# A change to a kernel

A Trainium2 kernel in Tile for eight cores. Each change is traced through the code before it is run; then its result is given, and at the end why.

## The inputs

From the reference program:

~~~python
D_MODEL = 1024
BATCH = 1
SEQ = 512
DEPTH = 1
HEAD_DIM = 64
SSD_HEADS = 16
SSD_GROUPS = 2
SSD_STATE = 128
SSD_CONV = 4
SSD_CHUNK = 128
SSD_WIDTH = SSD_HEADS * HEAD_DIM
SSD_BC_WIDTH = SSD_GROUPS * SSD_STATE
SSD_XBC_WIDTH = SSD_WIDTH + 2 * SSD_BC_WIDTH
FOX_HEADS = 16
FOX_WIDTH = FOX_HEADS * HEAD_DIM
Q_BLOCK = 128
MIX_WIDTH = SSD_WIDTH + FOX_WIDTH
D_FF = 2816
FFN_CONV = 3
NORM_EPS = 1e-6
Z_END = SSD_WIDTH
XBC_END = Z_END + SSD_XBC_WIDTH
DT_END = XBC_END + SSD_HEADS
Q_END = DT_END + FOX_WIDTH
K_END = Q_END + FOX_WIDTH
V_END = K_END + FOX_WIDTH
IN_COLS = V_END + FOX_HEADS
kernel_name = 'hybrid_ssd_fox_convffn_layer'
_drawn_inputs = setup_float32
def setup_float32(seed: int = 0) -> dict:
    key = jax.random.key(0)
    ks = jax.random.split(key, 20)
    L = DEPTH
    def nrm(k, shape, scale):
        return jax.random.normal(k, shape, jnp.float32) * scale
    def gain(k, n):
        return 1.0 + 0.02 * jax.random.normal(k, (L, n), jnp.float32)
    dt = jnp.exp(jax.random.uniform(ks[5], (L, SSD_HEADS), jnp.float32, math.log(1e-3), math.log(1e-1)))
    dt_bias = dt + jnp.log(-jnp.expm1(-dt))
    return {
        'x': nrm(ks[0], (BATCH, SEQ, D_MODEL), 1.0),
        'norm_mix_w': gain(ks[1], D_MODEL),
        'w_in': nrm(ks[2], (L, D_MODEL, IN_COLS), D_MODEL ** -0.5),
        'ssd_conv_w': nrm(ks[3], (L, SSD_CONV, SSD_XBC_WIDTH), SSD_CONV ** -0.5),
        'ssd_conv_b': nrm(ks[4], (L, SSD_XBC_WIDTH), 0.02),
        'ssd_dt_bias': dt_bias,
        'ssd_a_log': jnp.log(jax.random.uniform(ks[6], (L, SSD_HEADS), jnp.float32, 1.0, 16.0)),
        'ssd_d': 1.0 + 0.1 * jax.random.normal(ks[7], (L, SSD_HEADS), jnp.float32),
        'ssd_norm_w': gain(ks[8], SSD_WIDTH),
        'fox_f_bias': jax.random.uniform(ks[9], (L, FOX_HEADS), jnp.float32, 2.0, 5.0),
        'fox_q_norm_w': gain(ks[10], HEAD_DIM),
        'fox_k_norm_w': gain(ks[11], HEAD_DIM),
        'w_out': nrm(ks[12], (L, MIX_WIDTH, D_MODEL), MIX_WIDTH ** -0.5),
        'norm_ffn_w': gain(ks[13], D_MODEL),
        'w_up': nrm(ks[14], (L, D_MODEL, 2 * D_FF), D_MODEL ** -0.5),
        'ffn_conv_w': nrm(ks[15], (L, FFN_CONV, 2 * D_FF), FFN_CONV ** -0.5),
        'ffn_conv_b': nrm(ks[16], (L, 2 * D_FF), 0.02),
        'w_down': nrm(ks[17], (L, D_FF, D_MODEL), D_FF ** -0.5),
    }
def setup_float32(seed=0):
    import zlib
    import numpy as np
    out = dict(_drawn_inputs(seed))
    spreads = {}
    factors = {'norm_mix_w': 2.676,
     'ssd_conv_b': 3.407,
     'ssd_norm_w': 4.867,
     'fox_q_norm_w': 8.0,
     'fox_k_norm_w': 8.0,
     'norm_ffn_w': 4.27,
     'ffn_conv_b': 4.466,
     'ssd_d': 22.612}
    for name, (base, spread) in spreads.items():
        noise = np.random.default_rng([zlib.crc32(name.encode()), seed]).standard_normal(out[name].shape)
        drawn = base * np.exp(spread * noise) if base else spread * noise
        out[name] = jnp.asarray(drawn.astype(out[name].dtype))
    for name, factor in factors.items():
        out[name] = (out[name] * factor).astype(out[name].dtype)
    return out
def setup_inputs():
    return {k: jnp.asarray(v).astype(jnp.bfloat16) for k, v in setup_float32(0).items()}
~~~

## The kernel

This version passes the check below. Parts that the changes do not touch are left out, as marked.

~~~python
import concourse.bass as bass
import concourse.tile as tile
from concourse import mybir
BF = mybir.dt.bfloat16
F32 = mybir.dt.float32
F16 = mybir.dt.float16
ALU = mybir.AluOpType
ACT = mybir.ActivationFunctionType
AX = mybir.AxisListType
EPS = 1e-6
ALL = ("core_a", "core_b", "hbm")
PROJ = {"z": 0, "x": 1024, "q": 2576, "k": 3600, "v": 4624}
# ... lines 13 to 22 left out
def kernel(tc, ins, outs):
    nc = tc.nc
    G = [list(range(8))]
    sy, ve, sc, gp, pe = nc.sync, nc.vector, nc.scalar, nc.gpsimd, nc.tensor
    sb = tc.sbuf_pool(name="sb", bufs=1)
    psp = tc.psum_pool(name="ps", bufs=8)
    wk = tc.sbuf_pool(name="wk", bufs=2)
    wk3 = tc.sbuf_pool(name="wk3", bufs=4)
    with sb as sb, psp as psp, wk as wk, wk3 as wk3:
        def T(shape, dt, name, tag=None):
            return sb.tile(shape, dt, name=name, tag=tag or name)
        def PS(shape=(128, 512), dt=F32):
            return psp.tile(list(shape), dt, name="ps", tag="ps")
# ... lines 36 to 41 left out
        x_in = ins["x"][0]
        xs = T([128, 4, 1024], BF, "xs", "big0")
        for i in range(4):
            sy.dma_start(out=xs[:, i, :], in_=x_in[i * 128:(i + 1) * 128, :])
        nc.scalar.preload_act_table_set("natural_log_exp_and_others")
        pid = sy.partition_id()
        grp = pid // 4
        win = ins["w_in"][0]
        stgA = T([8, 128], BF, "stgA")
        stg = T([14, 128], BF, "stg")
        sc.dma_start(out=stgA[:], in_=ins["norm_mix_w"][0].rearrange("(k p) -> k p", p=128))
        small = T([128, 8], BF, "small")
        sc.dma_start(out=small[:, 0:2], in_=ins["ssd_dt_bias"][0].partition_broadcast(128))
        sc.dma_start(out=small[:, 2:4], in_=ins["fox_f_bias"][0].partition_broadcast(128))
        sc.dma_start(out=small[:, 4:6], in_=ins["ssd_a_log"][0].partition_broadcast(128))
        ident = T([128, 128], BF, "ident")
        gp.memset(ident[:], 1.0)
        gp.affine_select(out=ident[:], in_=ident[:], compare_op=ALU.is_equal, fill=0.0, base=0, pattern=[[-1, 128]], channel_multiplier=1)
        idh = T([128, 128], F16, "idh")
        gp.tensor_copy(out=idh[:], in_=ident[:])
        epsT = T([128, 1], F32, "epsT")
        gp.memset(epsT[:], EPS)
        gp.dma_start(out=small[:, 6:8], in_=ins["ssd_d"][0].partition_broadcast(128))
        for n, nm in ((12, "fox_q_norm_w"), (13, "fox_k_norm_w")):
            gp.dma_start(out=stg[n:n + 1, :].rearrange("a (h c) -> a h c", h=2), in_=ins[nm][0:1, :].unsqueeze(1).broadcast_to([1, 2, 64]))
        gp.dma_start(out=stg[0:8, :], in_=ins["ssd_norm_w"][0].rearrange("(k p) -> k p", p=128))
        gp.dma_start(out=stg[8:12, :], in_=ins["norm_ffn_w"][0].rearrange("(k p) -> k p", p=128))
        def wcols(col, n):
            return win[:, bass.ds(col, n)].rearrange("(k p) c -> p k c", p=128)
        wv = T([128, 8, 132], BF, "wv")
        sy.dma_start(out=wv[:, :, 0:128], in_=wcols(pid * 128 + 4624, 128))
        sy.dma_start(out=wv[:, :, 128:130], in_=wcols(pid * 2 + 2560, 2))
        sy.dma_start(out=wv[:, :, 130:132], in_=wcols(pid * 2 + 5648, 2))
        wt = {}
        def loadw(nm, col, n=128):
            wt[nm] = T([128, 8, n], BF, "w" + nm)
            sy.dma_start(out=wt[nm][:], in_=wcols(col, n))
        stc = T([8, 2, 128], BF, "stc")
        gp.memset(stc[:], 0.0)
# ... lines 81 to 93 stand in the diff
        for u in range(2):
            sy.dma_start(out=stf[4 * u:4 * u + 3, :], in_=ins["ffn_conv_w"][0][:, bass.ds(pid * 352 + u * 2816, 352)])
            sy.dma_start(out=stf[4 * u + 3:4 * u + 4, :], in_=ins["ffn_conv_b"][:, bass.ds(pid * 352 + u * 2816, 352)])
        wo = T([128, 16, 512], BF, "wo")
        for i in range(2):
            sy.dma_start(out=wo[:, i * 8:(i + 1) * 8, :], in_=ins["w_out"][0][i * 1024:(i + 1) * 1024, :].rearrange("(k p) c -> p k c", p=128))
        blk = pid // 2
        half = pid % 2
# ... lines 102 to 114 stand in the diff
                sy.dma_start(out=w[:], in_=ins["w_down"][0].rearrange("(r q) c -> q r c", q=352)[o:o + m])
        idf = T([128, 128], F32, "idf")
        gp.tensor_copy(out=idf[:], in_=ident[:])
        oneT = T([128, 1], F32, "oneT")
        gp.memset(oneT[:], 1.0)
        dAt = T([128, 4, 128], F32, "dAt")
        gp.memset(dAt[:], 0.0)
        ones_sc = T([128, 512], F32, "ones_sc")
        gp.memset(ones_sc[:], 1.0)
        onesr = T([128, 512], BF, "onesr")
        gp.memset(onesr[:], 1.0)
        def lnexp(out, in_, tmp, bias, scale=1.0):
            sc.activation(out=tmp, in_=in_, func=ACT.Ln, bias=bias, scale=scale)
            sc.activation(out=out, in_=tmp, func=ACT.Exp, scale=-0.5)
        mcol = T([128, 128], BF, "mcol")
        gp.memset(mcol[:], 0.0)
        gp.affine_select(out=mcol[:], in_=mcol[:], compare_op=ALU.is_ge, fill=-1e30, base=0, pattern=[[1, 128]], channel_multiplier=-1)
        selc = T([128, 4], F32, "selc")
        gp.tensor_tensor(out=selc[:], in0=idf[:, 0:4], in1=idf[:, 64:68], op=ALU.add)
        gp.tensor_tensor(out=selc[:], in0=selc[:], in1=idf[:, 96:100], op=ALU.add)
        gp.tensor_scalar(out=selc[:, 2:4], in0=selc[:, 2:4], scalar1=-1.0, scalar2=0.0, op0=ALU.mult, op1=ALU.add)
        sel = T([128, 4, 128], BF, "sel")
        gp.tensor_copy(out=sel[:], in_=selc[:].unsqueeze(2).broadcast_to([128, 4, 128]))
        blk64 = T([128, 128], BF, "blk64")
        gp.memset(blk64[:], 0.0)
        gp.memset(blk64[0:64, 0:64], 1.0 / 64)
        gp.memset(blk64[64:128, 64:128], 1.0 / 64)
        mrow = T([128, 128], BF, "mrow")
        gp.memset(mrow[:], 0.0)
        gp.affine_select(out=mrow[:], in_=mrow[:], compare_op=ALU.is_ge, fill=-1e30, base=0, pattern=[[-1, 128]], channel_multiplier=1)
        onesb = T([128, 128], BF, "onesb")
        gp.memset(onesb[:], 1.0)
        ones512 = T([128, 128], BF, "ones512")
        gp.memset(ones512[:], 1.0 / 512)
        MS = tc.manual_schedule(engines={mybir.EngineType.PE, mybir.EngineType.Activation, mybir.EngineType.DVE, mybir.EngineType.SP})
        with MS:
            hT = T([128, 8, 512], F16, "hT")
            ss = T([128, 4], F32, "ss")
            xn = T([128, 4, 1024], F16, "xn", "big1")
            rstd = T([128, 4], F32, "rstd")
            lns = T([128, 4], F32, "lns")
            tps = [PS((128, 2, 512), F16) for _ in range(4)]
            coef = T([128, 4], F32, "coef")
            ve.memset(coef[:, 2:4], -1.0)
            smf = T([128, 8], F32, "smf")
            pA = T([128, 8], F32, "pA")
            def sumsq(i):
                sq = wk.tile([128, 1024], BF, name="sqx", tag="sqx")
                if i % 2 == 0:
                    sc.activation(out=sq[:], in_=xs[:, i, :], func=ACT.Square, accum_out=ss[:, i:i + 1])
                else:
                    ve.scalar_tensor_tensor(out=sq[:], in0=xs[:, i, :], scalar=1.0, in1=xs[:, i, :], op0=ALU.mult, op1=ALU.mult, accum_out=ss[:, i:i + 1])
            def rs(i):
                lnexp(rstd[:, i:i + 1], ss[:, i:i + 1], lns[:, i:i + 1], epsT[:], 1.0 / 1024)
            def norm_t(i):
                ve.tensor_scalar(out=xn[:, i, :], in0=xs[:, i, :], scalar1=rstd[:, i:i + 1], scalar2=None, op0=ALU.mult)
                for k in range(8):
                    pe.transpose(tps[k // 2][:, k % 2, i * 128:(i + 1) * 128], xn[:, i, k * 128:(k + 1) * 128], idh[:])
            def evac(k, lo, hi, on_dve):
                if on_dve:
                    ve.tensor_scalar(out=hT[:, k, lo:hi], in0=tps[k // 2][:, k % 2, lo:hi], scalar1=pA[:, k:k + 1], scalar2=None, op0=ALU.mult)
                else:
                    sc.activation(out=hT[:, k, lo:hi], in_=tps[k // 2][:, k % 2, lo:hi], func=ACT.Copy, scale=pA[:, k:k + 1])
            keep_warm(10)
            sumsq(1)
            sumsq(0)
            rs(0)
            norm_t(0)
            keep_warm(1)
            rs(1)
            sumsq(3)
            sumsq(2)
            norm_t(1)
            keep_warm(2, 256)
            pst = PS((128, 8), BF)
            pe.transpose(pst[:], stgA[:], ident[0:8, 0:8])
            ve.tensor_copy(out=pA[:], in_=pst[:])
            rs(2)
            rs(3)
            norm_t(2)
            norm_t(3)
            keep_warm(1)
            ve.tensor_copy(out=smf[:], in_=small[:])
# ... lines 198 to 203 stand in the diff
            for k in range(8):
                for i in range(4):
# ... lines 206 to 323 stand in the diff
            ve.scalar_tensor_tensor(out=au[:], in0=u4f, scalar=-1.0, in1=u4f, op0=ALU.mult, op1=ALU.max)
            eu = T([128, 16], F32, "eu")
            sc.activation(out=eu[:], in_=au[:], func=ACT.Exp, scale=-1.0)
            sc.activation(out=eu[:], in_=eu[:], func=ACT.Ln, bias=oneT[:])
            ve.tensor_scalar(out=coef[:, 0:2], in0=coef[:, 0:2], scalar1=-1.0, scalar2=None, op0=ALU.mult)
            sp = T([128, 4, 4], F32, "sp")
# ... lines 330 to 524 stand in the diff
            gsq = wk.tile([128, 8, 128], BF, name="gsq", tag="sqx")
            ve.tensor_tensor(out=gsq[:], in0=ssdR[:], in1=ssdR[:], op=ALU.mult)
            gpz = PS((128, 2, 128))
            for g in range(2):
                for r in range(4):
                    pe.matmul(gpz[:, g, :], lhsT=ones512[:], rhs=gsq[:, 4 * g + r, :], start=(r == 0), stop=(r == 3))
            gl = T([128, 2, 128], F32, "gl")
            gr = T([128, 2, 128], BF, "gr")
            lnexp(gr[:], gpz[:], gl[:], epsT[:])
            ssdN = T([128, 8, 128], BF, "ssdN")
            for g in range(2):
                ve.tensor_tensor(out=ssdN[:, 4 * g:4 * g + 4, :], in0=ssdR[:, 4 * g:4 * g + 4, :], in1=gr[:, g, :].unsqueeze(1).broadcast_to([128, 4, 128]), op=ALU.mult)
            keep_warm(3)
            x1f = T([128, 4, 128], F32, "x1f")
            pay = T([128, 4, 128], BF, "pay")
            xsq = T([128, 4, 128], BF, "xsq")
            xga = T([128, 2, 8, 2, 128], BF, "xga", "big1")
            xg = [xga[:, n] for n in range(2)]
            po = [PS((128, 2, 128)) for _ in range(2)]
            ssl = T([128, 128], F32, "ssl")
            def ag(n):
                with tc.collective(replica_groups=G, shared_outs=[xg[n]], sems=1, stream=f"c{n}") as cc:
                    inc = cc.remote_dma_broadcast_einops(xg[n].rearrange("p r t f -> p r (t f)"), pay[:, 2 * n:2 * n + 2, :].rearrange("p t f -> p (t f)"), remote_sem=cc.sems[0], repeat="R p f -> S p R f")
                    cc.wait_inc(cc.sems[0], inc, acquire=[xg[n]])
            for n in range(2):
                for t in (2 * n, 2 * n + 1):
                    cs = slice(t * 128, (t + 1) * 128)
                    pe.matmul(po[n][:, t % 2, :], lhsT=xown[:, cs], rhs=ident[:], start=(t % 2 == 0), stop=False)
# ... lines 553 to 556 left out
                for t in (2 * n, 2 * n + 1):
                    cs = slice(t * 128, (t + 1) * 128)
                    for k in range(8):
                        pe.matmul(po[n][:, t % 2, :], lhsT=wo[:, 8 + k, cs], rhs=foxR[:, k, :], start=False, stop=(k == 7 and t % 2 == 1))
                ve.tensor_tensor(out=pay[:, 2 * n:2 * n + 2, :], in0=po[n][:], in1=pS[:, 8 + 2 * n:10 + 2 * n].unsqueeze(2).broadcast_to([128, 2, 128]), op=ALU.mult)
                sc.activation(out=xsq[:, 2 * n:2 * n + 2, :], in_=po[n][:], func=ACT.Square)
# ... lines 563 to 565 left out
            p = PS((128, 128))
            for t in range(4):
                pe.matmul(p[:], lhsT=onesb[:], rhs=xsq[:, t, :], start=(t == 0), stop=(t == 3))
            sc.copy(out=ssl[:], in_=p[:])
            ssR = T([128, 8, 128], F32, "ssR")
            with tc.collective(replica_groups=G, shared_outs=[ssR[:]], sems=1, stream="d") as cc:
                inc = cc.remote_dma_broadcast_einops(ssR[:], ssl[:], remote_sem=cc.sems[0], repeat="R p f -> S p R f")
                cc.wait_inc(cc.sems[0], inc, acquire=[ssR[:]])
# ... lines 574 to 577 left out
            p = PS()
            for t in range(4):
                pe.transpose(p[:, t * 128:(t + 1) * 128], x1f[:, t, :], idf[:])
# ... lines 581 to 584 left out
            ve.tensor_tensor(out=rF[:], in0=ssv[:, :, 0, :], in1=ssv[:, :, 1, :], op=ALU.add)
            lnF = wk.tile([128, 512], F32, name="lnF", tag="f2k")
            rFf = rF[:].rearrange("p a b -> p (a b)")
            lnexp(rFf, rFf, lnF[:], epsT[:], 1.0 / 1024)
            nc.scalar.preload_act_table_set("silu_and_others")
# ... lines 590 to 592 left out
            def up_mm(i, u, n):
                o, m = HS[i]
                if n == 0:
                    up[i, u] = PS()
                for q in range(4):
                    h, t = q // 2, q % 2
                    pe.matmul(up[i, u][0:m, :], lhsT=wup[u][:, h * 4 + n * 2 + t, o:o + m], rhs=xgv[n][:, :, h, t, :], start=(n == 0 and q == 0), stop=(n == 1 and q == 3))
            hps = {}
            def up_ev(i, u):
                o, m = HS[i]
                hp = wk3.tile([128, 514], BF, name="hp", tag="hp")
                gp.memset(hp[:, 0:2], 0.0)
                ve.tensor_tensor(out=hp[0:m, 2:514], in0=up[i, u][0:m, :], in1=rFf[0:m, :], op=ALU.mult)
# ... lines 606 to 608 left out
            def up_conv(i, u):
                o, m = HS[i]
                if u == 0 or i == 2:
                    p2 = PS()
# ... lines 613 to 618 left out
                else:
# ... lines 620 to 633 left out
                    with tc.collective(replica_groups=G, shared_outs=[aR[:]], sems=1, stream=f"e{i}") as cc:
                        inc = cc.remote_dma_broadcast_einops(aR[:], aS[:].rearrange("p a b c -> p (a b) c"), remote_sem=cc.sems[0], rearrange="R P S F -> S P R F")
                        cc.wait_inc(cc.sems[0], inc, acquire=[aR[:]])
# ... lines 637 to 668 left out
            for c in range(2):
                down(2, c)
                ve.tensor_tensor(out=yb[c][:], in0=D[c][:], in1=x1r[:, c * 256:(c + 1) * 256], op=ALU.add)
                with tc.collective(replica_groups=G, shared_outs=[yR[:, c]], sems=1, stream=f"f{c}") as cc:
                    inc = cc.remote_dma_broadcast_einops(yR[:, c], yb[c][:], remote_sem=cc.sems[0], repeat="R p f -> S p R f")
                    cc.wait_inc(cc.sems[0], inc, acquire=[yR[:, c]])
# ... lines 675 to 680 left out
~~~

## The check

Each version is built for the chip and then run in the instruction-level simulator with its race detector on. The run must end, and the outputs must be finite and agree with the reference within bounds. A version can fail by a data race, a semaphore race, a deadlock, NaN or inf, wrong values, a read of memory that it has not written, or a refusal by the build. The simulator fills memory that was never written with NaN and refuses most reads of bytes that still belong to an earlier tile. Tile gives a tile its slot at its first write; tiles of one tag take their slots in the order in which the code first writes them, while other ready work may be reordered; a deadlock over slots is found when the kernel is built. The race detector takes semaphore waits and drains, with what follows from them, as order. Queue order serves between TensorE's matmuls and transposes, except in the row-tile case below; on another engine it does not order a compute instruction's write after an earlier compute instruction's read, whatever the distance. It also counts as data races, when nothing orders them, two engines on one PSUM bank and 32-partition quadrant, reads included; two matmuls from different row tiles of one tiling mode into one bank and quadrant; and two Pool instructions in which different Q7 cores both read or both write the same 16 partitions, the cores being counted from each operand's start partition. A wait on an engine's compute instruction covers its earlier compute instructions. Most reads of SBUF or PSUM bytes last written under another tensor's name are refused, padding included.

## Change 1, to the kernel above

~~~diff
--- before.py
+++ after.py
@@ -81,13 +81,13 @@
         cw = ins["ssd_conv_w"][0]
         cb = ins["ssd_conv_b"]
         bcol = grp * 128 + (pid // 2) % 2 * 256 + pid % 2 * 64
-        loadw("q", pid * 128 + 2576)
+        sy.dma_start(out=stc[0:4, 1, 0:64], in_=cw[:, bass.ds(bcol + 1024, 64)])
+        sy.dma_start(out=stc[4:5, 1, 0:64], in_=cb[:, bass.ds(bcol + 1024, 64)])
         sy.dma_start(out=stc[0:4, 0, :], in_=cw[:, bass.ds(pid * 128, 128)])
         sy.dma_start(out=stc[4:5, 0, :], in_=cb[:, bass.ds(pid * 128, 128)])
-        sy.dma_start(out=stc[0:4, 1, 0:64], in_=cw[:, bass.ds(bcol + 1024, 64)])
-        sy.dma_start(out=stc[4:5, 1, 0:64], in_=cb[:, bass.ds(bcol + 1024, 64)])
+        loadw("BC", bcol + 2048, 64)
+        loadw("q", pid * 128 + 2576)
         loadw("k", pid * 128 + 3600)
-        loadw("BC", bcol + 2048, 64)
         loadw("x", pid * 128 + 1024)
         loadw("z", pid * 128)
         stf = T([8, 352], BF, "stf")
@@ -102,13 +102,13 @@
         xown = T([128, 512], BF, "xown")
         sy.dma_start(out=xown[:], in_=x_in[bass.ds(blk * 128, 128), bass.ds(half * 512, 512)])
         wup = []
-        for u in range(2):
-            w = T([128, 8, 352], BF, f"wup{u}")
-            wup.append(w)
-            sy.dma_start(out=w[:], in_=ins["w_up"][0][:, bass.ds(pid * 352 + u * 2816, 352)].rearrange("(k p) c -> p k c", p=128))
         HS = [(0, 128), (128, 128), (256, 96)]
         wd = []
-        def load_wd():
+        def load_ffn():
+            for u in range(2):
+                w = T([128, 8, 352], BF, f"wup{u}")
+                wup.append(w)
+                sy.dma_start(out=w[:], in_=ins["w_up"][0][:, bass.ds(pid * 352 + u * 2816, 352)].rearrange("(k p) c -> p k c", p=128))
             for i, (o, m) in enumerate(HS):
                 w = T([m, 8, 512], BF, f"wd{i}")
                 wd.append(w)
@@ -198,6 +198,11 @@
             for k in range(8):
                 evac(k, 0, 512, k % 2 == 0 or k == 7)
             sc.activation(out=coef[:, 0:2], in_=smf[:, 4:6], func=ACT.Exp)
+            dsk = T([128, 1], F32, "dsk")
+            ve.tensor_scalar(out=dsk[0:64], in0=smf[0:64, 6:7], scalar1=0.5, scalar2=None, op0=ALU.mult)
+            ve.tensor_scalar(out=dsk[64:128], in0=smf[64:128, 7:8], scalar1=0.5, scalar2=None, op0=ALU.mult)
+            diD = T([128, 128], BF, "diD")
+            ve.tensor_scalar(out=diD[:], in0=ident[:], scalar1=dsk[:], scalar2=None, op0=ALU.mult)
             vS = T([128, 4, 128], F16, "vS")
             u4 = T([128, 4, 4], F32, "u4")
             vps = [PS((128, 2, 132)) for _ in range(2)]
@@ -206,118 +211,211 @@
                     pe.matmul(vps[i // 2][:, i % 2, :], lhsT=hT[:, k, i * 128:(i + 1) * 128], rhs=wv[:, k, :], start=(k == 0 and i % 2 == 0), stop=(k == 7 and i % 2 == 1))
             for n in range(2):
                 ve.tensor_tensor(out=u4[:, 2 * n:2 * n + 2, :], in0=vps[n][:, :, 128:132], in1=smf[:, 0:4].unsqueeze(1).broadcast_to([128, 2, 4]), op=ALU.add)
-            def projT(nm, m=128):
-                p = PS()
+            pq = {}
+            def proj(nm):
+                m = 64 if nm == "BC" else 128
+                pq[nm] = PS()
                 for k in range(8):
-                    pe.matmul(p[0:m, :], lhsT=wt[nm][:, k, :], rhs=hT[:, k, :], start=(k == 0), stop=(k == 7))
-                return p
-            pads = {}
-            def padded(nm, p, m, on_act):
-                pad = T([m, 515], F16, "pad" + nm)
-                gp.memset(pad[:, 0:3], 0.0)
-                if on_act:
-                    sc.copy(out=pad[:, 3:515], in_=p[0:m, :])
-                else:
-                    ve.tensor_copy(out=pad[:, 3:515], in_=p[0:m, :])
-                pads[nm] = pad
-            nrm = {}
-            def qk_a(n, nm):
-                pq = projT(nm)
+                    pe.matmul(pq[nm][0:m, :], lhsT=wt[nm][:, k, :], rhs=hT[:, k, :], start=(k == 0), stop=(k == 7))
+            def v_out(n):
+                sc.copy(out=vS[:, 2 * n:2 * n + 2, :], in_=vps[n][:, :, 0:128])
+            prs = {}
+            def par_t():
+                prs["S"] = PS((128, 14), BF)
+                pe.transpose(prs["S"][:], stg[:], ident[0:14, 0:14])
+            def par_c():
+                ve.tensor_copy(out=pS[:], in_=prs["S"][:])
+                ve.tensor_scalar(out=wqk[:, 0:1], in0=pS[:, 12:13], scalar1=0.125, scalar2=None, op0=ALU.mult)
+                ve.tensor_copy(out=wqk[:, 1:2], in_=pS[:, 13:14])
+            pS = T([128, 14], F32, "pS")
+            wqk = T([128, 2], F32, "wqk")
+            pC = T([128, 2, 8], F32, "pC")
+            dgc = T([128, 2, 5, 128], BF, "dgc")
+            pF = T([128, 3, 8], F32, "pF")
+            def cvp_t():
+                prs["C"] = PS((128, 2, 16), BF)
+                for n in range(2):
+                    pe.transpose(prs["C"][:, n, 0:8], stc[:, n, :], ident[0:8, 0:8])
+            def cvp_c():
+                ve.tensor_copy(out=pC[:], in_=prs["C"][:, :, 0:8])
+            def diags(n):
+                for j in range(5):
+                    gp.tensor_scalar(out=dgc[:, n, j, :], in0=ident[:], scalar1=pC[:, n, j:j + 1], scalar2=0.5, op0=ALU.mult, op1=ALU.mult)
+            def ffp_t():
+                prs["F"] = PS((128, 3, 8), BF)
+                for i, (o, m) in enumerate(HS):
+                    pe.transpose(prs["F"][0:m, i, :], stf[:, o:o + m], ident[0:8, 0:8])
+            def ffp_c():
+                for i, (o, m) in enumerate(HS):
+                    ve.tensor_copy(out=pF[0:m, i, :], in_=prs["F"][0:m, i, :])
+            nrm, qkt = {}, {}
+            def qk_a(nm):
                 q2 = wk.tile([128, 512], BF, name="q2", tag="q2")
-                sc.activation(out=q2[:], in_=pq[:], func=ACT.Square)
-                return pq, q2
-            qkt = {}
-            def qk_m(nm, q2):
+                sc.activation(out=q2[:], in_=pq[nm][:], func=ACT.Square)
+                qkt[nm] = q2
+            def qk_m(nm):
                 m = PS()
-                pe.matmul(m[:], lhsT=blk64[:], rhs=q2[:], start=True, stop=True)
+                pe.matmul(m[:], lhsT=blk64[:], rhs=qkt[nm][:], start=True, stop=True)
                 qkt[nm] = m
             def qk_r(nm):
                 ln = wk.tile([128, 512], F32, name="ln", tag="f2k")
                 ri = wk.tile([128, 512], F32, name="ri", tag="ri")
                 lnexp(ri[:], qkt[nm][:], ln[:], epsT[:])
                 qkt[nm] = ri
-            def qk_n(n, nm, pq):
+            def qk_n(nm):
+                n = 0 if nm == "q" else 1
                 nrm[nm] = T([128, 512], F16, "n" + nm)
-                ve.scalar_tensor_tensor(out=nrm[nm][:], in0=pq[:], scalar=wqk[:, n:n + 1], in1=qkt[nm][:], op0=ALU.mult, op1=ALU.mult)
-            sst = {}
-            def ssd_em(j):
+                ve.scalar_tensor_tensor(out=nrm[nm][:], in0=pq[nm][:], scalar=wqk[:, n:n + 1], in1=qkt[nm][:], op0=ALU.mult, op1=ALU.mult)
+            cum = T([128, 512], F32, "cum")
+            R = T([128, 512], BF, "R")
+            r1 = T([128, 512], F32, "r1")
+            negA = T([128, 4, 2], F32, "negA")
+            def cum_t():
+                prs["r"] = PS()
+                for i in range(4):
+                    pe.transpose(prs["r"][:, i * 128:(i + 1) * 128], dAt[:, i, :], idf[:])
+            def cum_s():
+                ve.tensor_tensor_scan(out=cum[:], data0=ones_sc[:], data1=prs["r"][:], initial=0.0, op0=ALU.mult, op1=ALU.add)
+            def r_hi(on_act=False):
+                if on_act:
+                    sc.copy(out=R[:], in_=cum[:])
+                else:
+                    ve.tensor_copy(out=R[:], in_=cum[:])
+            def r_res():
+                ve.tensor_tensor(out=r1[64:128], in0=cum[64:128, :], in1=R[64:128], op=ALU.subtract)
+            def r_mid():
+                ve.tensor_copy(out=R[64:128], in_=r1[64:128])
+            def r_lo():
+                ve.tensor_tensor(out=R[96:128], in0=r1[96:128], in1=R[96:128], op=ALU.subtract)
+            def neg_t():
+                prs["a"] = PS((128, 4, 4))
+                for i in range(4):
+                    pe.transpose(prs["a"][:, i, :], cum[0:4, i * 128:(i + 1) * 128], idf[0:4, 0:4])
+            def neg_c():
+                ve.tensor_scalar(out=negA[:], in0=prs["a"][:, :, 0:2], scalar1=-1.0, scalar2=None, op0=ALU.mult)
+            pads, ths = {}, {}
+            for nm, m in (("BC", 64), ("x", 128)):
+                pads[nm] = T([m, 515], F16, "pad" + nm)
+                gp.memset(pads[nm][:, 0:3], 0.0)
+            bcS = T([64, 512], F16, "bcS")
+            cvx = T([128, 512], F16, "cvx")
+            zs = T([128, 512], BF, "zs")
+            def pad(nm, on_act=False):
+                m = 64 if nm == "BC" else 128
+                if on_act:
+                    sc.copy(out=pads[nm][:, 3:515], in_=pq[nm][0:m, :])
+                else:
+                    ve.tensor_copy(out=pads[nm][:, 3:515], in_=pq[nm][0:m, :])
+            def conv(nm):
+                n, m = (1, 64) if nm == "BC" else (0, 128)
+                p2 = PS()
+                pe.matmul(p2[0:m, :], lhsT=dgc[0:m, n, 4, 0:m], rhs=onesr[0:m, :], start=True, stop=False)
+                for j in range(4):
+                    pe.matmul(p2[0:m, :], lhsT=dgc[0:m, n, j, 0:m], rhs=pads[nm][:, j:j + 512], start=False, stop=(j == 3))
+                pq[nm] = p2
+            def th(nm):
+                m = 64 if nm == "BC" else 128
+                ths[nm] = T([m, 512], F32, "th" + nm)
+                sc.activation(out=ths[nm][:], in_=pq[nm][0:m, :], func=ACT.Tanh, scale=0.5 if nm == "z" else 1.0)
+            def gate(nm):
+                m = 64 if nm == "BC" else 128
+                ve.scalar_tensor_tensor(out={"BC": bcS, "x": cvx, "z": zs}[nm][:], in0=ths[nm][:], scalar=1.0, in1=pq[nm][0:m, :], op0=ALU.add, op1=ALU.mult)
+            bcR = T([64, 8, 512], F16, "bcR", "big0")
+            BCT = T([128, 2, 512], F16, "BCT")
+            def exchange():
+                with tc.collective(replica_groups=G, shared_outs=[bcR[:]], sems=1, stream="bc") as cc:
+                    inc = cc.remote_dma_broadcast_einops(bcR[:], bcS[:], remote_sem=cc.sems[0], repeat="R p f -> S p R f")
+                    cc.wait_inc(cc.sems[0], inc, acquire=[bcR[:]])
+                for b in range(2):
+                    sy.dma_start(out=BCT[b * 64:(b + 1) * 64], in_=bcR[:].rearrange("p (g a b) f -> p g a b f", g=2, a=2)[:, bass.ds(grp, 1), :, b, :].rearrange("p g a f -> p (g a) f"))
+                load_ffn()
+            Es, Eps, cbs, yps = {}, {}, {}, {}
+            xdt = T([128, 4, 2, 64], BF, "xdt")
+            ssdS = T([128, 4, 2, 128], BF, "ssdS")
+            ssdR = T([128, 8, 128], BF, "ssdR")
+            def x_t():
+                prs["x"] = PS((128, 4, 128), F16)
+                for i in range(4):
+                    pe.transpose(prs["x"][:, i, :], cvx[:, i * 128:(i + 1) * 128], idh[:])
+            def x_dt(h):
+                ve.tensor_tensor(out=xdt[:, :, h, :], in0=prs["x"][:].rearrange("p a (h c) -> p a h c", h=2)[:, :, h, :],
+                                 in1=sph[:, :, h:h + 1].broadcast_to([128, 4, 64]), op=ALU.mult)
+            def em(j, h):
                 n = 512 - 128 * j
-                sst[j] = [None]
-                for h in range(2):
-                    ep = PS()
-                    pe.matmul(ep[:, 0:n], lhsT=sel[:, h, :], rhs=R[:, j * 128:512], start=True, stop=False)
-                    pe.matmul(ep[:, 0:128], lhsT=ident[:], rhs=mcol[:], start=False, stop=True)
-                    sst[j].append(ep)
-            def ssd_cb(j):
+                ep = PS()
+                pe.matmul(ep[:, 0:n], lhsT=sel[:, h, :], rhs=R[:, j * 128:512], start=True, stop=False)
+                pe.matmul(ep[:, 0:128], lhsT=ident[:], rhs=mcol[:], start=False, stop=True)
+                Eps[j, h] = ep
+            def ee(j, h):
                 n = 512 - 128 * j
-                cbp = PS()
-                pe.matmul(cbp[:, 0:n], lhsT=BCT[:, 0, j * 128:(j + 1) * 128], rhs=BCT[:, 1, j * 128:512], start=True, stop=True)
-                sst[j][0] = cbp
-            def ssd_e(j):
+                Es[j, h] = T([128, n], BF, f"E{j}{h}")
+                sc.activation(out=Es[j, h][:], in_=Eps[j, h][:, 0:n], func=ACT.Exp, bias=negA[:, j, h:h + 1])
+            def cb_(j):
                 n = 512 - 128 * j
-                for h in range(2):
-                    E = T([128, n], BF, f"E{j}{h}")
-                    sc.activation(out=E[:], in_=sst[j][1 + h][:, 0:n], func=ACT.Exp, bias=negA[:, j, h:h + 1])
-                    sst[j].append(E)
-            def ssd_w(j):
+                cbs[j] = PS()
+                pe.matmul(cbs[j][:, 0:n], lhsT=BCT[:, 0, j * 128:(j + 1) * 128], rhs=BCT[:, 1, j * 128:512], start=True, stop=True)
+            def w_(j, h):
                 n = 512 - 128 * j
-                for h in range(2):
-                    W = wk3.tile([128, 512], BF, name="W", tag="W")
-                    ve.tensor_tensor(out=W[:, 0:n], in0=sst[j][0][:, 0:n], in1=sst[j][3 + h][:], op=ALU.mult)
-                    Ws[j, h] = W
-            def ssd_y(j):
-                n = 512 - 128 * j
-                for h in range(2):
-                    pe.matmul(yp[64 * h:64 * h + 64, j * 128:512], lhsT=xdt[:, j, h, :], rhs=Ws[j, h][:, 0:n], start=False, stop=(j == 3))
+                ve.tensor_tensor(out=Es[j, h][:], in0=cbs[j][:, 0:n], in1=Es[j, h][:], op=ALU.mult)
+            def y0():
+                yps[0] = PS()
+                pe.matmul(yps[0][:], lhsT=diD[:], rhs=cvx[:], start=True, stop=False)
+            def y_(j, h):
+                pe.matmul(yps[0][64 * h:64 * h + 64, j * 128:512], lhsT=xdt[:, j, h, :], rhs=Es[j, h][:], start=False, stop=(j == 3))
+            def ssd_z():
+                ve.tensor_tensor(out=ssdS[:, :, 0, :], in0=yps[0][:].rearrange("p (a b) -> p a b", a=4), in1=zs[:].rearrange("p (a b) -> p a b", a=4), op=ALU.mult)
+            def ssd_send(on_act=False):
+                if on_act:
+                    sc.copy(out=ssdS[:, :, 1, :], in_=ssdS[:, :, 0, :])
+                else:
+                    ve.tensor_copy(out=ssdS[:, :, 1, :], in_=ssdS[:, :, 0, :])
+                with tc.collective(replica_groups=G, shared_outs=[ssdR[:]], sems=1, stream="a") as cc:
+                    inc = cc.remote_dma_broadcast_einops(ssdR[:], ssdS[:].rearrange("p a b c -> p (a b) c"), remote_sem=cc.sems[0], rearrange="R P S F -> S P R F")
+                    cc.wait_inc(cc.sems[0], inc, acquire=[ssdR[:]])
             foxS = T([128, 4, 2, 128], BF, "foxS")
-            Pns, PTs, ops = {}, {}, {}
-            Sps, Sms = {}, {}
-            def fox_s(i, h):
+            foxR = T([128, 8, 128], BF, "foxR")
+            Sm, Pm, nms, ls, PTp, PT, ops = {}, {}, {}, {}, {}, {}, {}
+            def fs(i, h):
                 n = 128 * (i + 1)
                 hs = slice(64 * h, 64 * h + 64)
                 Sp = PS()
                 pe.matmul(Sp[:, 0:n], lhsT=nrm["q"][hs, i * 128:(i + 1) * 128], rhs=nrm["k"][hs, 0:n], start=True, stop=False)
                 pe.matmul(Sp[:, 0:n], lhsT=sel[:, 2 + h, :], rhs=R[:, 0:n], start=False, stop=False)
                 pe.matmul(Sp[:, n - 128:n], lhsT=ident[:], rhs=mrow[:], start=False, stop=True)
-                Sms[i, h] = Sp
-            def fox_p(i, h):
+                Sm[i, h] = Sp
+            def fm(i, h):
                 n = 128 * (i + 1)
-                Sp = Sms[i, h]
-                nm_ = wk3.tile([128, 1], F32, name="nm", tag="nm")
-                ve.tensor_reduce(out=nm_[:], in_=Sp[:, 0:n], axis=AX.X, op=ALU.max, negate=True)
-                Pm = wk3.tile([128, 512], F16, name="Pm", tag="Pm")
-                l_ = wk3.tile([128, 1], F32, name="l", tag="l")
-                sc.activation(out=Pm[:, 0:n], in_=Sp[:, 0:n], func=ACT.Exp, bias=nm_[:], accum_out=l_[:])
-                Sps[i, h] = Pm, l_
-            def fox_n(i, h):
+                nms[i, h] = T([128, 1], F32, f"nm{i}{h}")
+                ve.tensor_reduce(out=nms[i, h][:], in_=Sm[i, h][:, 0:n], axis=AX.X, op=ALU.max, negate=True)
+            def fp(i, h):
                 n = 128 * (i + 1)
-                Pm, l_ = Sps[i, h]
-                ve.reciprocal(out=l_[:], in_=l_[:])
-                Pn = wk3.tile([128, 512], F16, name="Pn", tag="Pn")
-                ve.tensor_scalar(out=Pn[:, 0:n], in0=Pm[:, 0:n], scalar1=l_[:], scalar2=None, op0=ALU.mult)
-                Pns[i, h] = Pn
-            def fox_t(i, h):
-                ptp = PS((128, 4, 128), F16)
+                Pm[i, h] = T([128, n], F16, f"Pm{i}{h}")
+                ls[i, h] = T([128, 1], F32, f"l{i}{h}")
+                sc.activation(out=Pm[i, h][:], in_=Sm[i, h][:, 0:n], func=ACT.Exp, bias=nms[i, h][:], accum_out=ls[i, h][:])
+            def fn(i, h):
+                ve.reciprocal(out=ls[i, h][:], in_=ls[i, h][:])
+                ve.tensor_scalar(out=Pm[i, h][:], in0=Pm[i, h][:], scalar1=ls[i, h][:], scalar2=None, op0=ALU.mult)
+            def ft(i, h):
+                PTp[i, h] = PS((128, 4, 128), F16)
                 for j in range(i + 1):
-                    pe.transpose(ptp[:, j, :], Pns[i, h][:, j * 128:(j + 1) * 128], idh[:])
-                PTs[i, h] = ptp
-            def fox_c(i, h, on_act=False):
-                ptp = PTs[i, h]
-                PT = wk3.tile([128, 4, 128], F16, name="PT", tag="PT")
+                    pe.transpose(PTp[i, h][:, j, :], Pm[i, h][:, j * 128:(j + 1) * 128], idh[:])
+            def fc(i, h, on_act=False):
+                PT[i, h] = T([128, i + 1, 128], F16, f"PT{i}{h}")
                 if on_act:
-                    sc.copy(out=PT[:, 0:i + 1, :], in_=ptp[:, 0:i + 1, :])
+                    sc.copy(out=PT[i, h][:], in_=PTp[i, h][:, 0:i + 1, :])
                 else:
-                    ve.tensor_copy(out=PT[:, 0:i + 1, :], in_=ptp[:, 0:i + 1, :])
-                PTs[i, h] = PT
-            def fox_v(i, h):
-                if h == 0:
+                    ve.tensor_copy(out=PT[i, h][:], in_=PTp[i, h][:, 0:i + 1, :])
+            def fv(i, h):
+                if i not in ops:
                     ops[i] = PS((128, 128))
                 hs = slice(64 * h, 64 * h + 64)
                 for j in range(i + 1):
-                    pe.matmul(ops[i][hs, :], lhsT=vS[:, j, hs], rhs=PTs[i, h][:, j, :], start=(j == 0), stop=(j == i))
-            def fox_o(i):
-                ve.tensor_copy(out=foxS[:, i, 0, :], in_=ops[i][:])
-                sc.copy(out=foxS[:, i, 1, :], in_=ops[i][:])
+                    pe.matmul(ops[i][hs, :], lhsT=vS[:, j, hs], rhs=PT[i, h][:, j, :], start=(j == 0), stop=(j == i))
+            def fo(i, b, on_act=False):
+                if on_act:
+                    sc.copy(out=foxS[:, i, b, :], in_=ops[i][:])
+                else:
+                    ve.tensor_copy(out=foxS[:, i, b, :], in_=ops[i][:])
             ve.tensor_scalar(out=u4[:, :, 2:4], in0=u4[:, :, 2:4], scalar1=-1.0, scalar2=None, op0=ALU.mult)
             au = T([128, 16], F32, "au")
             u4f = u4[:].rearrange("p a b -> p (a b)")
@@ -330,195 +428,168 @@
             ve.scalar_tensor_tensor(out=sp[:].rearrange("p a b -> p (a b)"), in0=u4f, scalar=0.0, in1=eu[:], op0=ALU.max, op1=ALU.add)
             for c in (0, 2, 3):
                 ve.tensor_tensor(out=dAt[:, :, c * 32:c * 32 + 4], in0=sp[:], in1=coef[:].unsqueeze(1).broadcast_to([128, 4, 4]), op=ALU.mult)
-            pq, q2 = qk_a(0, "q")
-            for n in range(2):
-                sc.copy(out=vS[:, 2 * n:2 * n + 2, :], in_=vps[n][:, :, 0:128])
-            pst = PS((128, 14), BF)
-            pe.transpose(pst[:], stg[:], ident[0:14, 0:14])
-            prm = PS((128, 2, 16), BF)
-            for n in range(2):
-                pe.transpose(prm[:, n, 0:8], stc[:, n, :], ident[0:8, 0:8])
-            pC = T([128, 2, 8], F32, "pC")
-            ve.tensor_copy(out=pC[:], in_=prm[:, :, 0:8])
-            pS = T([128, 14], F32, "pS")
-            ve.tensor_copy(out=pS[:], in_=pst[:])
-            dgc = T([128, 2, 5, 128], BF, "dgc")
-            for n in (1, 0):
-                for j in range(5):
-                    gp.tensor_scalar(out=dgc[:, n, j, :], in0=ident[:], scalar1=pC[:, n, j:j + 1], scalar2=0.5, op0=ALU.mult, op1=ALU.mult)
-            wqk = T([128, 2], F32, "wqk")
-            ve.tensor_scalar(out=wqk[:, 0:1], in0=pS[:, 12:13], scalar1=0.125, scalar2=None, op0=ALU.mult)
-            ve.tensor_copy(out=wqk[:, 1:2], in_=pS[:, 13:14])
-            def conv(n, nm, m=128):
-                p2 = PS()
-                pe.matmul(p2[0:m, :], lhsT=dgc[0:m, n, 4, 0:m], rhs=onesr[0:m, :], start=True, stop=False)
-                for j in range(4):
-                    pe.matmul(p2[0:m, :], lhsT=dgc[0:m, n, j, 0:m], rhs=pads[nm][:, j:j + 512], start=False, stop=(j == 3))
-                return p2
-            def silu(out, p2, scale, m=128):
-                th = wk.tile([128, 512], F32, name="th", tag="ri")
-                sc.activation(out=th[0:m, :], in_=p2[0:m, :], func=ACT.Tanh, scale=scale)
-                return lambda: ve.scalar_tensor_tensor(out=out, in0=th[0:m, :], scalar=1.0, in1=p2[0:m, :], op0=ALU.add, op1=ALU.mult)
-            pk, k2 = qk_a(1, "k")
-            qk_m("q", q2)
+            sph = T([128, 4, 4], F32, "sph")
+            ve.tensor_scalar(out=sph[:], in0=sp[:], scalar1=0.5, scalar2=None, op0=ALU.mult)
+            cvp_t()
+            proj("BC")
+            v_out(1)
+            sc.preload_act_table_set("exp_and_others")
+            cvp_c()
+            diags(1)
+            proj("k")
+            pad("BC")
+            v_out(0)
+            diags(0)
+            conv("BC")
+            qk_a("k")
+            cum_t()
+            th("BC")
+            qk_m("k")
+            proj("q")
+            gate("BC")
+            sc.preload_act_table_set("natural_log_exp_and_others")
+            cum_s()
+            exchange()
+            qk_r("k")
+            r_hi()
+            proj("x")
+            r_res()
+            qk_a("q")
+            r_mid()
+            r_lo()
+            qk_m("q")
+            pad("x", True)
+            em(1, 1)
+            par_t()
+            neg_t()
             qk_r("q")
-            rp = PS()
-            for i in range(4):
-                pe.transpose(rp[:, i * 128:(i + 1) * 128], dAt[:, i, :], idf[:])
-            cum = T([128, 512], F32, "cum")
-            ve.tensor_tensor_scan(out=cum[:], data0=ones_sc[:], data1=rp[:], initial=0.0, op0=ALU.mult, op1=ALU.add)
-            pbc = projT("BC", 64)
-            qk_m("k", k2)
-            qk_r("k")
-            nc.scalar.preload_act_table_set("exp_and_others")
-            padded("BC", pbc, 64, False)
-            qk_n(0, "q", pq)
-            ap_ = PS((128, 4, 4))
-            for i in range(4):
-                pe.transpose(ap_[:, i, :], cum[0:4, i * 128:(i + 1) * 128], idf[0:4, 0:4])
-            pcv = conv(1, "BC", 64)
-            R = T([128, 512], BF, "R")
-            r1 = T([128, 512], F32, "r1")
-            ve.tensor_copy(out=R[:], in_=cum[:])
-            qk_n(1, "k", pk)
-            ve.tensor_tensor(out=r1[64:128], in0=cum[64:128, :], in1=R[64:128], op=ALU.subtract)
-            bcS = T([64, 512], F16, "bcS")
-            f = silu(bcS[:], pcv, 1.0, 64)
-            f()
-            bcR = T([64, 8, 512], F16, "bcR", "big0")
-            BCT = T([128, 2, 512], F16, "BCT")
-            with tc.collective(replica_groups=G, shared_outs=[bcR[:]], sems=1, stream="bc") as cc:
-                inc = cc.remote_dma_broadcast_einops(bcR[:], bcS[:], remote_sem=cc.sems[0], repeat="R p f -> S p R f")
-                cc.wait_inc(cc.sems[0], inc, acquire=[bcR[:]])
-            for b in range(2):
-                sy.dma_start(out=BCT[b * 64:(b + 1) * 64], in_=bcR[:].rearrange("p (g a b) f -> p g a b f", g=2, a=2)[:, bass.ds(grp, 1), :, b, :].rearrange("p g a f -> p (g a) f"))
-            load_wd()
-            ve.tensor_copy(out=R[64:128], in_=r1[64:128])
-            ve.tensor_tensor(out=R[96:128], in0=r1[96:128], in1=R[96:128], op=ALU.subtract)
-            negA = T([128, 4, 2], F32, "negA")
-            ve.tensor_scalar(out=negA[:], in0=ap_[:, :, 0:2], scalar1=-1.0, scalar2=None, op0=ALU.mult)
-            pxp = projT("x")
-            padded("x", pxp, 128, True)
-            pz = projT("z")
-            U = [(i, h) for i in (3, 2, 1, 0) for h in range(2)]
-            fox_s(*U[0])
-            fox_s(*U[1])
-            fox_p(*U[0])
-            fox_p(*U[1])
-            px = conv(0, "x")
-            ssd_em(0)
-            cvx = T([128, 512], F16, "cvx")
-            silu(cvx[:], px, 1.0)()
-            pfp = PS((128, 3, 8), BF)
-            for i, (o, m) in enumerate(HS):
-                pe.transpose(pfp[0:m, i, :], stf[:, o:o + m], ident[0:8, 0:8])
-            pF = T([128, 3, 8], F32, "pF")
-            for i, (o, m) in enumerate(HS):
-                ve.tensor_copy(out=pF[0:m, i, :], in_=pfp[0:m, i, :])
-            dgF = T([128, 18, 128], BF, "dgF")
+            par_c()
             for k in range(8):
                 gp.tensor_scalar(out=wo[:, k, :], in0=wo[:, k, :], scalar1=pS[:, k:k + 1], scalar2=1.0, op0=ALU.mult, op1=ALU.mult)
+            conv("x")
+            neg_c()
+            qk_n("k")
+            qk_n("q")
+            sc.preload_act_table_set("exp_and_others")
+            em(0, 0)
+            proj("z")
+            th("x")
+            ee(0, 0)
+            gate("x")
+            ee(1, 1)
+            cb_(0)
+            th("z")
+            cb_(2)
+            em(0, 1)
+            w_(0, 0)
+            em(1, 0)
+            ee(0, 1)
+            cb_(1)
+            gate("z")
+            fs(3, 0)
+            ee(1, 0)
+            w_(0, 1)
+            em(2, 1)
+            x_t()
+            ee(2, 1)
+            em(3, 0)
+            w_(1, 0)
+            em(2, 0)
+            cb_(3)
+            ee(3, 0)
+            y0()
+            x_dt(1)
+            ffp_t()
+            ffp_c()
+            dgF = T([128, 18, 128], BF, "dgF")
             for i, (o, m) in enumerate(HS):
                 for u in range(2):
                     for j in range(3):
                         if u == 0 or i == 2:
                             gp.tensor_scalar(out=dgF[0:m, i * 6 + u * 3 + j, :], in0=ident[0:m, :], scalar1=pF[0:m, i, 4 * u + j:4 * u + j + 1], scalar2=1.0, op0=ALU.mult, op1=ALU.mult)
-            sph = T([128, 4, 4], F32, "sph")
-            ve.tensor_copy(out=sph[:], in_=sp[:])
-            ve.tensor_scalar(out=sph[:], in0=sph[:], scalar1=0.5, scalar2=None, op0=ALU.mult)
-            dsk = T([128, 1], F32, "dsk")
-            ve.tensor_scalar(out=dsk[0:64], in0=smf[0:64, 6:7], scalar1=0.5, scalar2=None, op0=ALU.mult)
-            ve.tensor_scalar(out=dsk[64:128], in0=smf[64:128, 7:8], scalar1=0.5, scalar2=None, op0=ALU.mult)
-            diD = T([128, 128], BF, "diD")
-            ve.tensor_scalar(out=diD[:], in0=ident[:], scalar1=dsk[:], scalar2=None, op0=ALU.mult)
-            ssd_e(0)
-            fox_s(*U[2])
-            fox_s(*U[3])
-            fox_n(*U[0])
-            fox_p(*U[2])
-            fox_p(*U[3])
-            zs = T([128, 512], BF, "zs")
-            silu(zs[:], pz, 0.5)()
-            xdt = T([128, 4, 2, 64], BF, "xdt")
-            Ws = {}
-            ssd_em(1)
-            tx = PS((128, 4, 128), F16)
-            for i in range(4):
-                pe.transpose(tx[:, i, :], cvx[:, i * 128:(i + 1) * 128], idh[:])
-            for h in range(2):
-                ve.tensor_tensor(out=xdt[:, :, h, :], in0=tx[:].rearrange("p a (h c) -> p a h c", h=2)[:, :, h, :],
-                                 in1=sph[:, :, h:h + 1].broadcast_to([128, 4, 64]), op=ALU.mult)
-            ssd_e(1)
-            fox_n(*U[1])
-            ssd_cb(0)
-            fox_t(*U[0])
-            ssd_em(2)
-            ssd_cb(1)
-            fox_c(*U[0], True)
-            ssd_e(2)
-            ssd_w(0)
-            fox_t(*U[1])
-            ssd_em(3)
-            ssd_cb(2)
-            ssd_cb(3)
-            fox_c(*U[1], True)
-            ssd_e(3)
-            ssd_w(1)
-            yp = PS()
-            pe.matmul(yp[:], lhsT=diD[:], rhs=cvx[:], start=True, stop=False)
-            ssd_y(0)
-            fox_v(*U[0])
-            fox_n(*U[2])
-            ssd_y(1)
-            ssd_w(2)
-            ssd_w(3)
-            fox_v(*U[1])
-            fox_t(*U[2])
-            fox_c(*U[2], True)
-            ssd_y(2)
-            fox_s(*U[4])
-            fox_s(*U[5])
-            ssd_y(3)
-            fox_n(*U[3])
-            ssdS = T([128, 4, 2, 128], BF, "ssdS")
-            ve.tensor_tensor(out=ssdS[:, :, 0, :], in0=yp[:].rearrange("p (a b) -> p a b", a=4), in1=zs[:].rearrange("p (a b) -> p a b", a=4), op=ALU.mult)
-            ve.tensor_copy(out=ssdS[:, :, 1, :], in_=ssdS[:, :, 0, :])
-            ssdR = T([128, 8, 128], BF, "ssdR")
-            with tc.collective(replica_groups=G, shared_outs=[ssdR[:]], sems=1, stream="a") as cc:
-                inc = cc.remote_dma_broadcast_einops(ssdR[:], ssdS[:].rearrange("p a b c -> p (a b) c"), remote_sem=cc.sems[0], rearrange="R P S F -> S P R F")
-                cc.wait_inc(cc.sems[0], inc, acquire=[ssdR[:]])
-            fox_p(*U[4])
-            fox_p(*U[5])
-            fox_v(*U[2])
-            fox_t(*U[3])
-            fox_c(*U[3], True)
-            fox_s(*U[6])
-            fox_s(*U[7])
-            fox_o(3)
-            fox_p(*U[6])
-            fox_p(*U[7])
+            ee(2, 0)
+            fs(2, 1)
+            w_(3, 0)
+            w_(2, 0)
+            fs(2, 0)
+            x_dt(0)
+            w_(2, 1)
+            y_(0, 0)
+            fm(3, 0)
+            fs(1, 0)
+            y_(0, 1)
+            w_(1, 1)
+            fs(0, 0)
+            fp(3, 0)
+            y_(1, 0)
+            fm(2, 0)
+            y_(1, 1)
+            em(3, 1)
+            fm(1, 0)
+            fs(3, 1)
+            fp(2, 0)
+            fn(3, 0)
+            y_(2, 0)
+            ee(3, 1)
+            fm(0, 0)
+            fs(0, 1)
+            fm(3, 1)
+            y_(2, 1)
+            fp(0, 0)
+            fs(1, 1)
+            fp(1, 0)
+            y_(3, 0)
+            w_(3, 1)
+            ft(3, 0)
+            fm(0, 1)
+            fp(3, 1)
+            y_(3, 1)
+            fn(1, 0)
+            ssd_z()
+            ft(1, 0)
+            fc(3, 0, True)
+            fm(2, 1)
+            ssd_send(True)
+            fv(3, 0)
+            fm(1, 1)
+            fp(2, 1)
+            fn(2, 0)
+            fn(3, 1)
+            fp(1, 1)
+            ft(2, 0)
+            fn(2, 1)
+            ft(3, 1)
+            fc(2, 0, True)
+            fn(1, 1)
+            ft(2, 1)
+            fc(1, 0)
+            fc(3, 1, True)
+            ft(1, 1)
+            fc(2, 1)
+            fv(2, 0)
+            fv(1, 0)
+            fp(0, 1)
+            fn(0, 0)
+            fv(3, 1)
+            fc(1, 1)
+            ft(0, 0)
+            fv(2, 1)
+            fn(0, 1)
+            fc(0, 0, True)
+            fv(1, 1)
+            fo(3, 1)
+            ft(0, 1)
+            fo(2, 0, True)
+            fv(0, 0)
+            fo(1, 0)
+            fc(0, 1, True)
+            fo(3, 0)
+            fo(2, 1, True)
+            fv(0, 1)
+            fo(1, 1, True)
+            fo(0, 0, True)
+            fo(0, 1)
             nc.scalar.preload_act_table_set("natural_log_exp_and_others")
-            fox_n(*U[4])
-            fox_v(*U[3])
-            fox_n(*U[5])
-            fox_t(*U[4])
-            fox_t(*U[5])
-            fox_o(2)
-            fox_n(*U[6])
-            fox_n(*U[7])
-            fox_c(*U[4], True)
-            fox_c(*U[5])
-            fox_t(*U[6])
-            fox_t(*U[7])
-            fox_v(*U[4])
-            fox_v(*U[5])
-            fox_c(*U[6], True)
-            fox_c(*U[7])
-            fox_v(*U[6])
-            fox_v(*U[7])
-            fox_o(1)
-            fox_o(0)
-            foxR = T([128, 8, 128], BF, "foxR")
             with tc.collective(replica_groups=G, shared_outs=[foxR[:]], sems=1, stream="b") as cc:
                 inc = cc.remote_dma_broadcast_einops(foxR[:], foxS[:].rearrange("p a b c -> p (a b) c"), remote_sem=cc.sems[0], rearrange="R P S F -> S P R F")
                 cc.wait_inc(cc.sems[0], inc, acquire=[foxR[:]])
~~~

### Trace

1. The diff, hunk by hunk.
 - Hunk 1: SP load order. `stc` and `wBC` come earlier, `wq` later.
 - Hunk 2: the `wup` loads join `wd` in `load_ffn`.
 - Hunk 3: `dsk`, `diD` move before the V projection.
 - Hunk 4: helpers are rewritten. `E`, `Pm` are overwritten in place; `W`, `Pn`, `Pm`, `PT`, `nm`, `l` leave the rotating `wk3` tags; `th` leaves tag `ri`.
 - Hunk 5: a new interleaved order, with PSUM tag `ps` (8 slots) and three table switches before the final one.

2. Loads. `stc` is cleared by `gp.memset(stc[:], 0.0)` and then filled in rows 0:5, with the same sources and slices as before. `loadw("BC", bcol + 2048, 64)` gives `wBC` [128,8,64], which matches `proj`'s m = 64. `wup` is still filled in the order u = 0, 1, and its first printed reader is `up_mm`, far after `exchange()`, which calls `load_ffn()`. No index changes, so this closes.

3. Early `dsk`. Is `smf` written first? `ve.tensor_copy(out=smf[:], in_=small[:])` stands just before the evacuations, and `small` columns 6:8 come from the `ssd_d` DMA. Both halves of `dsk` are written before `diD` reads it. Closed.

4. Names used before definition. `par_c` closes over `pS` and `wqk`, which are assigned a few lines below its definition and well before its call. `x_dt` uses `sph`, made before `cvp_t()`. `x_t` uses `cvx`, allocated above it. `gate`'s dictionary holds three tiles that all exist. Omitted later lines may use a removed helper; the printed later lines use `pS`, `wo`, `foxR`, `ssdR`, `HS`, `wup`, and all remain.

5. PSUM slots, first part, counted in written order. If every allocation fits within 8 after the releases written before it, that order is itself a feasible schedule.
 - `vps` 2, `C` 3, `BC` 4; `v_out(1)` and `cvp_c` leave 2; `k` 3; `pad("BC")` and `v_out(0)` leave `k`.
 - conv BC 2, cum transposes 3, mean k 4, `q` 5. `gate`, `cum_s`, `qk_r("k")` leave k, q.
 - `x` 3, mean q 4, minus x is 3; `em(1,1)` 4, `S` 5, `a` 6; `qk_r("q")`, `par_c` leave 4; conv x 5; `neg_c` and both `qk_n` leave e11 and x.
 - `em(0,0)` and `proj("z")` make 4. After `ee(0,0)`, `gate("x")`, `ee(1,1)` only z is live.

6. PSUM slots, middle.
 - cb0, cb2, e01, e10 with z: 5. Minus e01 plus cb1: 5. Minus z plus s30: 5.
 - `ee(1,0)` and `w_(0,1)` leave cb2, cb1, s30; e21 and the x transposes 5; minus e21, plus e30 and e20: 6; `cb_(3)` 7; `ee(3,0)` 6; `y0` 7; `ffp_t` 8.
 - `ffp_c` and `ee(2,0)` bring 6. `fs(2,1)` and `fs(2,0)` bring 8. `x_dt(0)` and `w_(2,1)` bring 6.
 - s10 7, minus cb1, s00 7, minus s30 is 6, e31 7, s31 8.

7. PSUM slots, last part.
 - The eight are cb3, yp, s21, s20, s10, s00, e31, s31. `fp(2,0)` and `ee(3,1)` free two before `fs(0,1)` makes 7; `fp(0,0)` frees one before `fs(1,1)` makes 7.
 - `fp(1,0)` and `w_(3,1)` leave 5; P30 6; `fp(3,1)` and `ssd_z` leave 4. From there the count never passes 5.
 - The peak is exactly 8 of 8, three times. A permanent tile held by `keep_warm` would break this, but its body is left out and nothing printed shows one. No slot deadlock follows from the printed lines.

8. The BC chain. `cvp_c` → `diags(1)` → `conv("BC")` reads `dgc[0:64,1,...]` and `padBC`; columns 0:3 are from Pool's memset and 3:515 from `pad("BC")`. `th` then `gate` fill all of `bcS` before `exchange()`. `bcR` takes `big0` from `xs`; the last `xs` reader is `norm_t(3)`, long before. PE's first need of `BCT` is `cb_(0)`. Could the collective wait on something behind `cb_(0)`? Its data need `gate("BC")`, which precedes `cb_(0)` on every queue. Pool's `dgF` work does wait for `ffp_t` after `cb_(0)`, but it is written after the exchange and the exchange does not depend on it. Closed.

9. Split of the cumulative sum. `r_hi`, `r_res`, `r_mid`, `r_lo` come in that order, all before `em(1,1)`. Rows 96:128 become r1 minus the middle part, rows 64:96 keep the middle part, and `sel` sums rows h, 64+h, 96+h. `neg_c` precedes `ee(0,0)`. The values stand.

10. In-place `w_`: `out=Es, in0=cbs` (PSUM), `in1=Es`. One PSUM input, identical element addresses for input and output, bf16 as the old `W` was. Every `ee(j,h)` precedes its `w_(j,h)`, which precedes its `y_(j,h)`: the last is `ee(3,1)`, `w_(3,1)`, `y_(3,1)`. `fn` scales `Pm` over itself at equal addresses; the Trainium skill's warning on VectorE modes concerns a shifted overlap, not this.

11. Accumulation of yp. `y0` starts the whole 128×512 bank; all `y_` use `start=False`. Only `y0` clears bits there, and the other groups sit in other banks, since two live tiles never share one. `xdt` half 1 is written by `x_dt(1)`, half 0 by `x_dt(0)`, both before `y_(0,0)`. `ssd_z` follows `y_(3,1)`. In `fv`, each `start` clears only its own 64 partitions, as the Trainium skill's PSUM page measures zero regions per quadrant, so head 1 leaves head 0's sum intact.

12. Fox chain per unit. (3,0): `fs`, `fm`, `fp`, `fn`, `ft`, `fc`, `fv` in order. (1,1): `fs`, `fm`, `fp`, `fn`, `ft`, `fc`, `fv`. (0,1): `fs`, `fm`, `fp` late, `fn`, `ft`, `fc`, `fv`. Is any `fo` ahead of its second head? `fo(2,0)` follows `fv(2,1)`, `fo(1,0)` follows `fv(1,1)`, `fo(0,0)` follows `fv(0,1)`, `fo(3,1)` follows `fv(3,1)`. All eight `foxS` pieces are written before the collective. ACT and DVE both read `ops[0]`; Tile serializes engines on one tile's bank.

13. Tables. Tanh for BC runs under `exp_and_others`; both `qk_r` run under the natural-log set after its preload; `th("x")`, `th("z")`, `ee`, `fp` follow the return to the exp set. The last preload serves later `lnexp`. Closed.

14. Space. Gone: four tags of 4 × 1024 B, 16384, plus eight small slots, 256. New: `Pm` 5120, `PT` 5120, three `th` of 2048 = 6144, sixteen small ones 512. Growth is about 256 B per partition, too small to sum further. `ri`, `f2k`, `q2` now serve only k and q in this stage, within two buffers.

15. Weighing. No ordering, value, table or slot fault appears. The riskiest new access is the eighth PSUM tile at `fs(3,1)`, closed by `fp(3,0)` having released s30 before it. The forecast is a pass, with residual doubt over `keep_warm` and the exact space margin.

Verdict before the run: it passes the check (chance of passing: 85 in 100).

### Result

The version passed the check.

## Why change 1 passed

A near version read memory that it had not written, or went out of bounds:

~~~text
concourse.bass_interp.WorkerFailure: Worker process crashed during simulation: 1 (exit code 1), 2 (exit code 1), 3 (exit code 1), 4 (exit code 1), 5 (exit code 1), 6 (exit code 1), 7 (exit code 1), 8 (exit code 1)
Worker 1 raised RuntimeError: Attempt to read data for sbuf tensor pS_340 (id: 52) accessed memory that's uninitialized
(The other workers' errors are in this exception's `raised`, and on stderr.)
~~~

From that version to this one:

~~~diff
--- before.py
+++ after.py
@@ -451,6 +451,4 @@
             cum_s()
             exchange()
-            for k in range(8):
-                gp.tensor_scalar(out=wo[:, k, :], in0=wo[:, k, :], scalar1=pS[:, k:k + 1], scalar2=1.0, op0=ALU.mult, op1=ALU.mult)
             qk_r("k")
             r_hi()
@@ -467,4 +465,6 @@
             qk_r("q")
             par_c()
+            for k in range(8):
+                gp.tensor_scalar(out=wo[:, k, :], in0=wo[:, k, :], scalar1=pS[:, k:k + 1], scalar2=1.0, op0=ALU.mult, op1=ALU.mult)
             conv("x")
             neg_c()
~~~

The easiest place to break was `pS`. Its data are now written only by the helper's `ve.tensor_copy(out=pS[:], in_=prs["S"][:])`, so every reader must be called after `par_c()`. The Pool loop `gp.tensor_scalar(out=wo[:, k, :], ..., scalar1=pS[:, k:k + 1], ...)` stands directly after that call, and `par_t()` has already filled `prs["S"]`.

The near version had the same loop right after `exchange()`, before `par_c()`. Its message names "sbuf tensor pS_340" as uninitialized. It does not name the reading instruction, but this loop is the only read of `pS` written ahead of `par_c()`, and its move is the only difference. The rule comes from the code and the message: Tile takes dependencies from the order in which the code writes the accesses, so a read written ahead of its producer has no write to wait for.

The other changed reads follow their writers too: `diags(1)` follows `cvp_c()`, the `dgF` loop follows `ffp_c()`, and `x_dt` follows the writing of `sph`. PSUM tag `ps` reaches 8 live tiles of 8 at `ffp_t()`, `fs(2, 0)` and `fs(3, 1)` and never 9, as far as the printed lines show.

The trace in hindsight. Steps 5 to 7 hold: recounted, the peak is 8, three times, though the near version has the same count and failed. Step 14 recounts too: 16640 bytes gone, 16896 new, a growth of 256.

There is a gap. Step 4 treated `pS` only as a name defined before its call. No step asked who writes its bytes before the Pool loop that scales `wo`, which is where the near version failed; step 15 named a PSUM slot as the riskiest access instead.

Step 7 rested on the left-out body of `keep_warm`; steps 4 and 14 left unseen later uses and the total space open. The passing result settles these for the build and the simulator, not for a chip.

To carry over. When a reordering moves a tile's only write into a helper called later, find every reader of that tile, including loops on other engines such as Pool, and check that each stands after the call that writes it and not merely after the tile's declaration.
